# A change to a kernel

A Trainium2 kernel in Tile. Each change is traced through the code before it is run; then its result is given, and at the end why.

## The inputs

From the reference program:

~~~python
D_MODEL = 2048
BATCH = 1
SEQ = 256
DEPTH = 1
D_MIX = D_MODEL
RET_HEADS = 8
RET_DK = 128
RET_DV = 128
RET_QK_WIDTH = RET_HEADS * RET_DK
RET_WIDTH = RET_HEADS * RET_DV
RET_CHUNK = 128
SWA_HEADS = 16
SWA_KV_HEADS = 2
SWA_HEAD_DIM = 64
SWA_WIDTH = SWA_HEADS * SWA_HEAD_DIM
SWA_KV_WIDTH = SWA_KV_HEADS * SWA_HEAD_DIM
WINDOW = 128
MEM_LEN = 256
XA_HEADS = 4
XA_HEAD_DIM = D_MODEL // XA_HEADS
D_FF = 5632
ROPE_THETA = 10000.0
EPS = 1e-6
IN_SIZES = [RET_QK_WIDTH, RET_QK_WIDTH, RET_WIDTH, RET_WIDTH, SWA_WIDTH, SWA_KV_WIDTH, SWA_KV_WIDTH]
IN_COLS = sum(IN_SIZES)
IN_SPLITS = [int(v) for v in np.cumsum(IN_SIZES)[:-1]]
kernel_name = "hymba_retention_swa_macaron_block"
_drawn_inputs = setup_inputs
def setup_inputs(seed: int = 0) -> dict:
    key = jax.random.key(seed)
    ks = jax.random.split(key, 24)
    f32 = jnp.float32
    L, D = DEPTH, D_MODEL
    def w(k, shape, fan_in):
        return jax.random.normal(k, shape, f32) * (fan_in ** -0.5)
    def gain(k, shape):
        return 1.0 + 0.02 * jax.random.normal(k, shape, f32)
    return {
        "x": jax.random.normal(ks[0], (BATCH, SEQ, D), f32),
        "mem": jax.random.normal(ks[1], (BATCH, MEM_LEN, D), f32),
        "ffn1_norm": gain(ks[2], (L, D)),
        "ffn1_w_gate": w(ks[3], (L, D, D_FF), D),
        "ffn1_w_up": w(ks[4], (L, D, D_FF), D),
        "ffn1_w_down": w(ks[5], (L, D_FF, D), D_FF),
        "mix_norm": gain(ks[6], (L, D)),
        "w_in": w(ks[7], (L, D, IN_COLS), D),
        "ret_gn_gain": gain(ks[8], (L, RET_WIDTH)),
        "swa_sinks": 0.5 * jax.random.normal(ks[9], (L, SWA_HEADS), f32),
        "w_out": w(ks[10], (L, D_MIX, D), D_MIX),
        "xa_norm": gain(ks[11], (L, D)),
        "mem_norm": gain(ks[12], (L, D)),
        "xa_wq": w(ks[13], (L, D, D), D),
        "xa_wkv": w(ks[14], (L, D, 2 * D), D),
        "xa_wo": w(ks[15], (L, D, D), D),
        "ffn2_norm": gain(ks[16], (L, D)),
        "ffn2_w_gate": w(ks[17], (L, D, D_FF), D),
        "ffn2_w_up": w(ks[18], (L, D, D_FF), D),
        "ffn2_w_down": w(ks[19], (L, D_FF, D), D_FF),
        "final_norm": gain(ks[20], (D,)),
    }
def setup_inputs(seed=0):
    import zlib
    import numpy as np
    out = dict(_drawn_inputs(seed))
    spreads = {}
    factors = {'ffn1_norm': 5.414,
     'mix_norm': 3.41,
     'ret_gn_gain': 7.801,
     'swa_sinks': 62.656,
     'xa_norm': 8.0,
     'mem_norm': 8.0,
     'ffn2_norm': 7.964,
     'final_norm': 8.242}
    for name, (base, spread) in spreads.items():
        noise = np.random.default_rng([zlib.crc32(name.encode()), seed]).standard_normal(out[name].shape)
        drawn = base * np.exp(spread * noise) if base else spread * noise
        out[name] = __import__('jax').numpy.asarray(drawn.astype(out[name].dtype))
    for name, factor in factors.items():
        out[name] = (out[name] * factor).astype(out[name].dtype)
    return out
~~~

## The kernel

This version passes the check below. Parts that the changes do not touch are left out, as marked.

~~~python
import math
from contextlib import ExitStack
import numpy as np
import concourse.bass as bass
import concourse.tile as tile
from concourse import mybir
from concourse.masks import make_identity
from concourse._compat import with_exitstack
F32 = mybir.dt.float32
F32R = mybir.dt.float32r
AF = mybir.ActivationFunctionType
ALU = mybir.AluOpType
AX = mybir.AxisListType
P = 128
S = 256
D = 2048
DFF = 5632
KD = D // P
RH = 8
SH = 16
EPS = 1e-6
NEG = -3.0e38
C_COSR, C_SINR, C_COSS, C_SINS, C_MASK, C_END = 0, 256, 512, 640, 768, 1024
G_FFN1, G_MIX, G_XA, G_MEM, G_FFN2, G_GN = 0, 16, 32, 48, 64, 80
LOOKAHEAD = 3
AHEAD = 4
TAIL = 4
WARM = 9
FIRST = 16
TURN = 6
SWA_EVERY = 5
@with_exitstack
def decoder_block(ctx: ExitStack, tc: tile.TileContext, a: dict, out: bass.AP):
    nc = tc.nc
    const = ctx.enter_context(tc.tile_pool(name="const", bufs=1))
    wpool = ctx.enter_context(tc.tile_pool(name="wpool", bufs=4))
    work = ctx.enter_context(tc.tile_pool(name="work", bufs=1))
    small = ctx.enter_context(tc.tile_pool(name="small", bufs=8))
    dram = ctx.enter_context(tc.tile_pool(name="dram", bufs=4, space=bass.MemoryType.DRAM))
    ps_acc = ctx.enter_context(tc.tile_pool(name="ps_acc", bufs=2, space=bass.MemoryType.PSUM))
    ps_tmp = ctx.enter_context(tc.tile_pool(name="ps_tmp", bufs=4, space=bass.MemoryType.PSUM))
    uid = [0]
    def nm(s):
        uid[0] += 1
        return f"{s}_{uid[0]}"
    def blk(dt=F32R):
        return work.tile([P, 4, 2, S], dt, tag="blk", name=nm("blk"), bufs=13)
    def t2k(dt=F32):
        return work.tile([P, 512], dt, tag="t2k", name=nm("t2k"), bufs=7)
    def tmp_ps(dt=F32):
        return ps_tmp.tile([P, 512], dt, tag="tmp", name=nm("tmp"))
    def sm(n, tag="sm"):
        return small.tile([P, n], F32, tag=tag, name=nm(tag))
    def copy(dst, src, **kw):
        return nc.scalar.activation(dst, src, AF.Copy, **kw)
    def halves(hi, lo, src):
        copy(hi, src)
        nc.vector.tensor_tensor(lo, src, hi, ALU.subtract)
    hT = [const.tile([P, 4, S], F32, tag=f"h{b}", name=f"h{b}") for b in range(4)]
    gains = const.tile([P, 88], F32, tag="gains", name="gains")
    ident = const.tile([P, P], F32, tag="ident", name="ident")
    identr = const.tile([P, P], F32R, tag="identr", name="identr")
    ctab = const.tile([P, C_END], F32, tag="ctab", name="ctab")
    sinks = const.tile([P, SH], F32, tag="sinks", name="sinks")
    mhalf = const.tile([P, 4], F32, tag="mhalf", name="mhalf")
    nc.scalar.dma_start(hT[0][:, :1, :], a["x"][:P, :1, :])
    nc.scalar.dma_start(gains, a["gains"])
    make_identity(nc, ident)
    nc.vector.memset(mhalf, -0.5)
    nc.vector.tensor_copy(identr, ident)
    ones = const.tile([P, 1], F32, tag="ones", name="ones")
    nc.vector.memset(ones, 1.0)
    warm = tmp_ps()
    for _ in range(WARM):
        nc.tensor.matmul(warm[:, :P], ident, ident, start=True, stop=True)
    st = {}
    units = []
    tasks = []
    clock = [0]
    def later(delay, fn):
        tasks.append((clock[0] + delay, len(tasks), fn))
    def when(ready, delay, fn):
        def attempt():
            if ready():
                fn()
            else:
                later(1, attempt)
        later(delay, attempt)
    def order(after, ins):
        tc.add_manual_dep(
            ins, after.name,
            mybir.DependencyInfo(mybir.DependencyClass.NoSync, mybir.DependencyReason.DATA),
            reason="program order",
        )
    anchored = (mybir.EngineType.PE, mybir.EngineType.Activation, mybir.EngineType.DVE)
    seen = [0, {}]
    def look():
        known = nc.cur_bb.bb.instructions
        for ins in known[seen[0] :]:
            seen[1][ins.engine] = ins
        seen[0] = len(known)
        return dict(seen[1])
    def run(x):
        tasks.remove(x)
        last = look()
        at = seen[0]
        x[2]()
        for ins in nc.cur_bb.bb.instructions[at:]:
            if ins.engine in anchored and ins.engine in last:
                order(last[ins.engine], ins)
    def run_due():
        while True:
            due = [x for x in tasks if x[0] <= clock[0]]
            if not due:
                return
            run(min(due, key=lambda x: (x[0], x[1])))
    def run_until(ready):
        while not ready():
            run(min(tasks, key=lambda x: (x[0], x[1])))
    class Unit:
        def __init__(self, w, index, n, lhs, done, blocks, per_half=False, pair=False):
            self.w, self.n, self.lhs, self.done = w[2 * index : 2 * index + 2] if pair else w[index], n, lhs, done
            self.blocks, self.per_half, self.pair = list(blocks), per_half, pair
            self.then = None
            units.append(self)
        def steps(self):
            per = 1024 // self.n
            out = [
                (self, b, range(i * per, (i + 1) * per), b if self.pair else b * (4 // per) + i)
                for b in self.blocks
                for i in range(4 // per)
            ]
            return [x + (i == 0, i == len(out) - 1) for i, x in enumerate(out)]
    def together():
        units[-2].then = units[-1]
# ... lines 136 to 148 left out
    def load(w, piece, count):
        wf = wpool.tile([P, 2, 1024], F32, tag="wf", name=nm("wf"), bufs=3)
        nc.sync.dma_start(wf[:, :count, :], w[piece : piece + count].rearrange("c p n -> p c n"))
        return [wf[:, i, :] for i in range(count)]
    def load_pair(w, piece):
        wf = wpool.tile([P, 2, 1024], F32, tag="wf", name=nm("wf"), bufs=3)
        nc.sync.dma_start(wf, w[:, piece].rearrange("f p n -> p f n"))
        v = wf.rearrange("p f (k n) -> p k f n", n=S)
        return [v[:, 2 * i : 2 * i + 2] for i in range(2)]
    def split(wf, n, parts, after=None):
        wh, wl = (wpool.tile([P, 1024], F32R, tag=x, name=nm(x)) for x in ("wh", "wl"))
# ... lines 160 to 170 left out
        return [x.rearrange("p (k n) -> p k n", n=n) for x in (wh, wl)]
    def pin(engines=None):
        prev = {}
        for ins in nc.cur_bb.bb.instructions:
            if engines is not None and ins.engine not in engines:
                continue
            if ins.engine in prev:
                order(prev[ins.engine], ins)
            prev[ins.engine] = ins
    def run_stream():
# ... lines 181 to 183 left out
        for i in range(0, FIRST, 4):
            if i == 0:
                both, dst = [], []
                for u, _, _, piece, _, _ in steps[:2]:
                    wf = wpool.tile([P, 2, 1024], F32, tag="wf", name=nm("wf"), bufs=3)
# ... lines 189 to 202 left out
        def fetch(upto):
            while len(loaded) < min(upto, len(steps)):
                at = len(loaded)
                u, piece = steps[at][0], steps[at][3]
                if u.pair:
                    loaded.extend(load_pair(u.w, piece))
                else:
                    two = at + 1 < len(steps) and steps[at + 1][0] is u and steps[at + 1][3] == piece + 1
                    loaded.extend(load(u.w, piece, 1 + two))
        def prepare(upto):
            fetch(upto)
            while nxt[0] < min(upto, len(steps)):
                at = nxt[0]
                if at == 0:
                    ready[at] = split(loaded[at], steps[at][0].n, 2, lambda k: n1.some(0, [hT[0][:, k : k + 1, :]], k))
                else:
                    ready[at] = split(loaded[at], steps[at][0].n, 2 if at < 4 else 1)
                nxt[0] += 1
        def by_tokens(u, acc, x, wh, wl, ks, t, first, last):
            ts = slice(t * P, (t + 1) * P)
            o = acc[:, t, : u.n]
            for i, k in enumerate(ks):
                three(
                    o, x[:, k, 0, ts], x[:, k, 1, ts], wh[:, i, :], wl[:, i, :],
                    first and i == 0, last and i == len(ks) - 1,
                )
        held = []
        for at, (u, b, ks, _, first, last) in enumerate(steps):
# ... lines 231 to 242 left out
            if first:
                u.acc = [ps_acc.tile([P, 2, 512], F32, tag="acc", name=nm("acc"))] * 2
                if u.per_half:
                    u.acc[1] = ps_acc.tile([P, 2, 512], F32, tag="acc", name=nm("acc"))
            wh, wl = ready.pop(at)
            if at == 0:
                for i, k in enumerate(ks):
                    for t in range(2):
                        by_tokens(u, u.acc[t], x, wh[:, i : i + 1, :], wl[:, i : i + 1, :], [k], t, first and i == 0, False)
            else:
                for t in range(2):
                    y = (u, u.acc[t], x, wh, wl, ks, t, first, last)
                    if u.per_half and t == 1 and at >= len(steps) - TAIL:
                        held.append(y)
                    else:
                        by_tokens(*y)
            clock[0] += 1
            if last:
                if u.per_half:
                    u.done(u.acc[0], 0)
                    for y in held:
                        by_tokens(*y)
                    u.done(u.acc[1], 1)
                else:
                    u.done(u.acc[0])
        run_until(lambda: not tasks)
        pin([mybir.EngineType.SP])
    def turn(src):
        tp = [tmp_ps() for _ in range(2)]
        for kk in range(4):
            for t in range(2):
                nc.tensor.transpose(
                    tp[kk // 2][:, (kk % 2) * S + t * P : (kk % 2) * S + (t + 1) * P], src(t, kk), ident
                )
        return tp
    def split_turned(tp, gcol):
        x = blk()
        for b in range(2):
            v = tp[b].rearrange("p (k s) -> p k s", k=2)
            if gcol is None:
                ks = slice(2 * b, 2 * b + 2)
                halves(x[:, ks, 0, :], x[:, ks, 1, :], v)
            else:
                gained(x[:, 2 * b : 2 * b + 2], v, gcol + 2 * b)
        return x
    def gained(x, v, gcol):
        for k in range(v.shape[1]):
            g = gains[:, gcol + k : gcol + k + 1]
            copy(x[:, k, 0, :], v[:, k, :], scale=g)
            nc.vector.scalar_tensor_tensor(x[:, k, 1, :], v[:, k, :], g, x[:, k, 0, :], ALU.mult, ALU.subtract)
    class Norm:
        def __init__(self, gcol, name, delay, spread=False):
            self.gcol, self.delay, self.spreads = gcol, delay, spread
            self.blocks = {}
            self.rs = const.tile([P, 2], F32, tag=name, name=name)
            self.sums = self.rows = None
            self.left = 4
            self.ready = False
        def block(self, b, src):
            self.some(b, src, 0)
        def some(self, b, src, k):
            if b not in self.blocks:
                self.blocks[b] = blk()
            x = self.blocks[b]
            for v in src:
                gained(x[:, k : k + v.shape[1]], v, self.gcol + 4 * b + k)
                k += v.shape[1]
        def stat(self, src):
            for v in src:
                for k in range(0, v.shape[1], 2):
                    y = t2k()
                    nc.scalar.activation(y.rearrange("p (k s) -> p k s", k=2), v[:, k : k + 2, :], AF.Square)
                    if self.sums is None:
                        self.sums = y
                    else:
                        nc.vector.tensor_tensor(self.sums, self.sums, y, ALU.add)
            self.left -= 1
            if self.left == 0:
                later(self.delay, self.finish)
        def finish(self):
            x = self.sums
            nc.vector.tensor_tensor(x[:, :S], x[:, :S], x[:, S:], ALU.add)
            tp = tmp_ps()
            for t in range(2):
                nc.tensor.matmul(tp[:, t : t + 1], x[:, t * P : (t + 1) * P], ones, start=True, stop=True)
            ms = sm(2, "ms")
            nc.vector.tensor_scalar(ms, tp[:, :2], 1.0 / D, EPS, ALU.mult, ALU.add)
            nc.gpsimd.tensor_tensor(self.rs, ms, mhalf[:, :2], ALU.pow)
            self.ready = True
            if self.spreads:
                later(3, self.spread)
        def spread(self):
            rep = t2k()[:, :S]
            for t in range(2):
                nc.vector.tensor_scalar(rep[:, t * P : (t + 1) * P], ones.broadcast_to([P, P]), self.rs[:, t : t + 1], None, ALU.mult)
            def turned():
                tp = tmp_ps()
                for t in range(2):
                    ts = slice(t * P, (t + 1) * P)
                    nc.tensor.transpose(tp[:, ts], rep[:, ts], ident)
                self.rows = work.tile([P, S], F32, tag="rows", name=nm("rows"), bufs=1)
                copy(self.rows, tp[:, :S])
            later(2, turned)
        def scale(self, t):
            return self.rs[:, t : t + 1]
        def spread_over(self, x):
            run_until(lambda: self.rows is not None)
            r = self.rows.rearrange("p (o s) -> p o s", o=1).broadcast_to([P, 2, S])
            nc.vector.tensor_tensor(x, x, r, ALU.mult)
    def squares_of(x):
        return x if len(x.shape) == 4 else x.rearrange("p (q g j) -> p q g j", q=4, g=4)
    def cross(src, then, delay=TURN):
        z = work.tile([P, 2, 512], F32, tag="t4k", name=nm("t4k"), bufs=2)
        for t, v in enumerate(src):
            nc.vector.transpose(z[:, t, :].rearrange("p (g q j) -> p q g j", g=4, q=4), squares_of(v))
        box = dram.tile([2 * P, 512], F32, tag="box", name=nm("box"))
        def write():
            nc.sync.dma_start(box.rearrange("(t p) n -> p t n", t=2), z)
        def read():
            far = box.rearrange("(i r) (g n) -> g r i n", r=32, g=4)
            for g in range(4):
                nc.gpsimd.dma_start(z[32 * g : 32 * g + 32].rearrange("p t (i n) -> p (t i) n", i=4), far[g])
        later(1, write)
        later(2, read)
        later(delay, lambda: then([z[:, t, :].rearrange("p (i q j) -> p q i j", i=4, q=4) for t in range(2)]))
    def halves_of(out, x):
        for t in range(2):
            hi, lo = (x[:, :, c, t * P : (t + 1) * P].rearrange("p q (a j) -> p q a j", a=4) for c in range(2))
            halves(hi, lo, out[t])
        return x
    def three(o, ah, al, bh, bl, start, stop):
        nc.tensor.matmul(o, ah, bh, start=start, stop=False)
        nc.tensor.matmul(o, ah, bl, start=False, stop=False)
        nc.tensor.matmul(o, al, bh, start=False, stop=stop)
    def to_h(w, lhs, factor, blocks, norm=None, then=None):
        def done(acc, b):
            def add(out):
                for t in range(2):
                    v = hT[b][:, :, t * P : (t + 1) * P].rearrange("p q (a j) -> p q a j", a=4)
                    nc.vector.tensor_tensor(v, v, out[t], ALU.add)
                if norm is not None:
                    norm.block(b, [hT[b]])
                    norm.stat([hT[b]])
                if then is not None:
                    then(b)
            if factor == 1.0:
                cross([acc[:, t, :] for t in range(2)], add)
            else:
                s = [t2k() for _ in range(2)]
                for t in range(2):
                    copy(s[t], acc[:, t, :], scale=factor)
                cross(s, add)
        for b in range(4):
            Unit(w, b, 512, lhs, lambda acc, b=b: done(acc, b), blocks, pair=True)
# ... lines 397 to 400 left out
        def gate_done(b):
            def done(acc):
                assert norm.ready
                gated[b] = [t2k() for _ in range(2)]
                for t in range(2):
                    nc.scalar.activation(gated[b][t], acc[:, t, :], AF.Silu, scale=norm.scale(t))
            return done
        def up_done(b):
            def done(acc):
                s = gated.pop(b)
                for t in range(2):
                    nc.vector.scalar_tensor_tensor(s[t], acc[:, t, :], norm.scale(t), s[t], ALU.mult, ALU.mult)
                def made(out):
                    acts[b] = halves_of(out, blk())
                cross(s, made)
            return done
# ... lines 417 to 424 left out
    for b in range(4):
# ... lines 426 to 429 left out
        later(4 * b + 2 * (b < 3), lambda b=b: n1.stat([hT[b]]))
    def load_x(b, lo, hi):
        nc.sync.dma_start(hT[b][:, lo:hi, :], a["x"][b * P : (b + 1) * P, lo:hi, :])
    def load_tables():
        nc.sync.dma_start(ctab, a["ctab"])
        nc.sync.dma_start(sinks, a["sinks"])
    later(24, load_tables)
    nmix = Norm(G_MIX, "nmix", 3, spread=True)
    def near_mix(b):
        if b == 0:
            st["dmat"] = blk(F32).rearrange("p k c s -> p (k c) s")
            nc.sync.dma_start(st["dmat"], a["dmat"].rearrange("p (n s) -> p n s", n=RH))
    def ffn1_down(g, acts, fbs):
        if g == 0:
            to_h(a["ffn1_w_down"], acts, 0.5, fbs)
        else:
            to_h(a["ffn1_w_down"], acts, 0.5, fbs, nmix, near_mix)
    ffn(n1, a["ffn1_w_gate"], a["ffn1_w_up"], ffn1_down)
    mixT = {}
    def rope(x, t, nh, dst):
        c, s1, s2 = (
            ctab[:, at + t * 64 : at + t * 64 + w].rearrange("p (o d) -> p o d", o=1).broadcast_to([P, nh, w])
            for at, w in ((C_COSS, 64), (C_SINS, 32), (C_SINS + 32, 32))
        )
        r = t2k()[:, : nh * 64].rearrange("p (n d) -> p n d", n=nh)
        nc.vector.tensor_tensor(r[:, :, :32], x[:, :, 32:], s1, ALU.mult)
        nc.vector.tensor_tensor(r[:, :, 32:], x[:, :, :32], s2, ALU.mult)
        nc.vector.tensor_tensor(x, x, c, ALU.mult)
        nc.vector.tensor_tensor(dst, x, r, ALU.add)
    def scaled(acc, t, n, norm):
        x = t2k()
        copy(x[:, :n], acc[:, t, :n], scale=norm.scale(t))
        return x
    def skv_done(acc):
        box = blk().rearrange("p k c s -> p (k c s)")
        st["k"] = box[:, :1024].rearrange("p (g c s) -> p g c s", g=2, c=2)
        st["v"] = box[:, 1024:1536].rearrange("p (t c d) -> p t c d", t=2, c=2)
        kd = []
        for t in range(2):
            x = scaled(acc, t, 256, nmix)
            halves(st["v"][:, t, 0, :], st["v"][:, t, 1, :], x[:, P:S])
            r = t2k()[:, :S].rearrange("p (g c d) -> p g c d", g=2, c=2)
            rope(x[:, :P].rearrange("p (g d) -> p g d", g=2), t, 2, r[:, :, 0, :])
            nc.vector.tensor_copy(r[:, :, 1, :], r[:, :, 0, :])
            kd.append(r)
        def turned():
            tp = tmp_ps()
            for g in range(2):
                for t in range(2):
                    nc.tensor.transpose(
                        tp[:, g * S + t * P : g * S + (t + 1) * P], kd[t][:, g, :, :].rearrange("p c d -> p (c d)"),
                        ident,
                    )
            halves(st["k"][:, :, 0, :], st["k"][:, :, 1, :], tp.rearrange("p (g s) -> p g s", g=2))
        later(4, turned)
    def swa_group(g, t, heads, q, probs):
        nh = len(heads)
        nkey = (t + 1) * P
        per = S // nkey
        s = t2k()
        sv3 = s.rearrange("p (n k) -> p n k", n=nh)
        mask = ctab[:, C_MASK + S - nkey : C_MASK + S].rearrange("p (o k) -> p o k", o=1).broadcast_to([P, per, nkey])
        for b in range(2):
            ps = tmp_ps().rearrange("p (n c k) -> p n c k", n=per, c=2)
            for n in range(per):
                nc.tensor.matmul(
                    ps[:, n, :, :], q[:, heads[b * per + n], t * P : (t + 1) * P], st["k"][:, g, :, :nkey],
                    start=True, stop=True,
                )
            sb = sv3[:, b * per : (b + 1) * per, :]
            nc.vector.scalar_tensor_tensor(sb, ps[:, :, 0, :], 64 ** -0.5, mask, ALU.mult, ALU.add)
            nc.vector.scalar_tensor_tensor(sb, ps[:, :, 1, :], 64 ** -0.5, sb, ALU.mult, ALU.add)
        h0 = g * 8 + heads[0]
        sk = sinks[:, h0 : h0 + nh]
        m, nmx, den, es = (sm(4, x)[:, :nh] for x in ("m", "nmx", "den", "es"))
        nc.vector.tensor_reduce(m, sv3, AX.X, ALU.max)
        nc.vector.tensor_tensor(m, m, sk, ALU.max)
        nc.vector.tensor_scalar(nmx, m, -1.0, None, ALU.mult)
        nc.vector.tensor_tensor(es, sk, m, ALU.subtract)
        for n in range(nh):
            nc.scalar.activation(sv3[:, n, :], sv3[:, n, :], AF.Exp, bias=nmx[:, n : n + 1], accum_out=den[:, n : n + 1])
        nc.scalar.activation(es, es, AF.Exp)
        nc.vector.tensor_tensor(den, den, es, ALU.add)
        nc.vector.reciprocal(den, den)
        nc.vector.tensor_tensor(
            sv3, sv3, den.rearrange("p (n o) -> p n o", o=1).broadcast_to([P, nh, nkey]), ALU.mult
        )
        def second():
            tp = tmp_ps()
            for n in range(4):
                nc.tensor.transpose(tp[:, n * P : (n + 1) * P], s[:, n * P : (n + 1) * P], ident)
            tv = tp.rearrange("p (n b s) -> p n b s", n=nh, b=t + 1)
            if not probs:
                if t == 0:
                    probs.append([t2k(F32R).rearrange("p (n s) -> p n s", n=4) for _ in range(2)])
                else:
                    x = blk().rearrange("p k c s -> p k (c s)").rearrange("p k (n s) -> p k n s", n=4)
                    probs.extend([x[:, 2 * kb, :, :], x[:, 2 * kb + 1, :, :]] for kb in range(2))
            ns = slice(heads[0] % 4, heads[0] % 4 + nh)
            for kb in range(t + 1):
                hi, lo = probs[kb]
                halves(hi[:, ns, :], lo[:, ns, :], tv[:, :, kb, :])
            if ns.stop == 4:
                later(4, lambda: swa_values(g, t, heads[-1] // 4, probs))
        later(5, second)
    def swa_values(g, t, u, probs):
        o = tmp_ps()
        for odd in range(2):
            od = o[:64, odd * S : (odd + 1) * S]
            for kb in range(t + 1):
                ph, pl = (x[:, odd::2, :] for x in probs[kb])
                vh, vl = (st["v"][:, kb, c, g * 64 : (g + 1) * 64] for c in range(2))
                three(od, vh, vl, ph, pl, kb == 0, kb == t)
        x = st["swa"][g][:, 2 * u : 2 * u + 2, :, t * P : (t + 1) * P]
        for odd in range(2):
            rows = slice(odd * 64, odd * 64 + 64)
            halves(x[rows, :, 0, :], x[rows, :, 1, :], o[:64, odd * S : (odd + 1) * S].rearrange("p (k s) -> p k s", k=2))
        st["swa_left"] -= 1
        if st["swa_left"] == 0:
            mixT[2], mixT[3] = st["swa"]
    def sq_done(g):
        def done(acc):
            if g == 0:
                st["swa"] = [blk() for _ in range(2)]
                st["swa_left"] = 8
            z = blk().rearrange("p k c s -> p (k c s)").rearrange("p (t n c d) -> p t n c d", t=2, n=8, c=2)
            q = blk().rearrange("p k c s -> p (k c) s")
            for t in range(2):
                x = scaled(acc, t, 512, nmix)
                r = t2k().rearrange("p (n d) -> p n d", n=8)
                rope(x.rearrange("p (n d) -> p n d", n=8), t, 8, r)
                halves(z[:, t, :, 0, :], z[:, t, :, 1, :], r)
            def turned(b):
                for n in (4 * b, 4 * b + 2):
                    tp = tmp_ps(F32R)
                    for i in range(2):
                        for t in range(2):
                            nc.tensor.transpose(
                                tp[:, i * S + t * P : i * S + (t + 1) * P],
                                z[:, t, n + i, :, :].rearrange("p c d -> p (c d)"), identr,
                            )
                    copy(q[:, n : n + 2, :], tp.rearrange("p (n s) -> p n s", n=2))
                probs = []
                for t, heads, p in (
                    (0, range(4 * b, 4 * b + 4), []),
                    (1, range(4 * b, 4 * b + 2), probs),
                    (1, range(4 * b + 2, 4 * b + 4), probs),
                ):
                    st["swa_at"] = max(st.get("swa_at", 0) + SWA_EVERY, clock[0] + 1)
                    later(st["swa_at"] - clock[0], lambda t=t, heads=tuple(heads), p=p: swa_group(g, t, heads, q, p))
            later(5, lambda: turned(0))
            later(6, lambda: turned(1))
        return done
    def rqk_done(g, which):
        def done(acc):
            def finish(out):
                if "rot" not in st:
                    st["rot"] = ctab[:, C_COSR : C_COSR + 512].rearrange("p (c s) -> p c s", c=2)
                    nmix.spread_over(st["rot"])
                if which == 0:
                    st["qk"] = blk(F32)
                qk = st["qk"]
                for t in range(2):
                    x = out[t]
                    cos, sin = (
                        st["rot"][:, c, t * P : (t + 1) * P].rearrange("p (o a j) -> p o a j", o=1, a=4)
                        .broadcast_to([P, 4, 4, 32]) for c in range(2)
                    )
                    r = squares_of(t2k())
                    nc.vector.tensor_tensor(r[:64], x[64:], sin[64:], ALU.mult)
                    nc.vector.tensor_tensor(r[64:], x[:64], sin[:64], ALU.mult)
                    nc.vector.tensor_tensor(x, x, cos, ALU.mult)
                    dst = qk[:, :, which, t * P : (t + 1) * P].rearrange("p q (a j) -> p q a j", a=4)
                    nc.vector.tensor_tensor(dst, x, r, ALU.add)
                if which == 1:
                    for i in range(4):
                        later(4 + i // 2, lambda i=i: ret_scores(g, i, qk))
            cross([acc[:, t, :] for t in range(2)], finish)
        return done
    def ret_scores(g, i, qk):
        ps = tmp_ps()
        nc.tensor.matmul(ps[:, :S], qk[:, i, 1, :P], qk[:, i, 0, :], start=True, stop=True)
        nc.tensor.matmul(ps[:, S : S + P], qk[:, i, 1, P:], qk[:, i, 0, P:], start=True, stop=True)
        sT = t2k()
        dm = st["dmat"][:, g * 4 + i, :]
        nc.vector.tensor_tensor(sT[:, :S], ps[:, :S], dm, ALU.mult)
        nc.vector.tensor_tensor(sT[:, S : S + P], ps[:, S : S + P], dm[:, :P], ALU.mult)
        st["sT", g, i] = sT
    def rv_done(g):
        def done(acc):
            v = [scaled(acc, t, 512, nmix) for t in range(2)]
            st["ret"] = v
            def half(t):
                o = tmp_ps()
                for i in range(4):
                    sT = st["sT", g, i]
                    cols = slice(i * P, (i + 1) * P)
                    if t == 0:
                        nc.tensor.matmul(o[:, cols], sT[:, :P], v[0][:, cols], start=True, stop=True)
                    else:
                        nc.tensor.matmul(o[:, cols], sT[:, P:S], v[0][:, cols], start=True, stop=False)
                        nc.tensor.matmul(o[:, cols], sT[:, S : S + P], v[1][:, cols], start=False, stop=True)
                mv = sm(8, "mv")
                rs = sm(4, "gnr")
                ve = sm(4, "gnv")
                for i in range(4):
                    bs = sm(6, "bs")
                    nc.vector.bn_stats(bs, o[:, i * P : (i + 1) * P])
                    nc.vector.bn_aggr(mv[:, 2 * i : 2 * i + 2], bs)
                mv3 = mv.rearrange("p (n c) -> p n c", c=2)
                nc.vector.tensor_scalar(ve, mv3[:, :, 1], EPS, None, ALU.add)
                nc.gpsimd.tensor_tensor(rs, ve, mhalf, ALU.pow)
                for i in range(4):
                    cols = slice(i * P, (i + 1) * P)
                    nc.vector.tensor_scalar(
                        v[t][:, cols], o[:, cols], mv[:, 2 * i : 2 * i + 1], rs[:, i : i + 1],
                        ALU.subtract, ALU.mult,
                    )
            later(4, lambda: half(1))
            later(5, lambda: half(0))
        return done
    def rg_done(g):
        def done(acc):
            ret = st["ret"]
            for t in range(2):
                sg = t2k()
                nc.scalar.activation(sg, acc[:, t, :], AF.Silu, scale=nmix.scale(t))
                nc.vector.tensor_tensor(ret[t], ret[t], sg, ALU.mult)
            def turned():
                tp = turn(lambda t, kk: ret[t][:, kk * P : (kk + 1) * P])
                mixT[g] = split_turned(tp, G_GN + 4 * g)
            later(3, turned)
        return done
    Unit(a["w_in_skv"], 0, 256, nmix.blocks, skv_done, range(4))
    for g in range(2):
        Unit(a["w_in_sq"], g, 512, nmix.blocks, sq_done(g), range(4))
        if g == 0:
            together()
    for g in range(2):
        for which in range(2):
            Unit(a["w_in_rqk"], which * 2 + g, 512, nmix.blocks, rqk_done(g, which), range(4), pair=True)
# ... lines 671 to 673 left out
    nmem = Norm(G_MEM, "nmem", 4)
    keys, vals, xo = {}, {}, {}
    def mem_block(b):
        if b % 2 == 0:
            st["mem"] = blk(F32).rearrange("p k c s -> p (k c) s")
        m = st["mem"][:, 4 * (b % 2) : 4 * (b % 2) + 4, :]
        nc.sync.dma_start(m, a["mem"][b * P : (b + 1) * P])
        def made():
            nmem.block(b, [m])
            nmem.stat([m])
        later(3, made)
    def out_done(b):
        nxa.stat([hT[b]])
        if b == 0:
            for b in range(4):
                later(1 + 4 * b, lambda b=b: mem_block(b))
    to_h(a["w_out"], mixT, 1.0, (2, 3, 0, 1), None, out_done)
    def k_done(i):
        put = put_done(nmem, keys, i)
        def done(acc):
            put(acc)
            if i == 0:
                for b in range(4):
                    later(2 + 3 * b, lambda b=b: nxa.block(b, [hT[b]]))
        return done
    def put_done(norm, dst, i, then=None):
        def done(acc):
            s = [scaled(acc, t, 512, norm) for t in range(2)]
            def made(out):
                dst[i] = halves_of(out, blk())
                if then is not None:
                    later(1, then)
            cross(s, made)
        return done
    def v_done(i):
        def done(acc):
            v = blk().rearrange("p k c s -> p (k c s)").rearrange("p (c t n) -> p c t n", c=2, t=2)
            for t in range(2):
                copy(v[:, 0, t, :], acc[:, t, :], scale=nmem.scale(t))
                nc.vector.scalar_tensor_tensor(
                    v[:, 1, t, :], acc[:, t, :], nmem.scale(t), v[:, 0, t, :], ALU.mult, ALU.subtract
                )
            vals[i] = v
            later(2, lambda: values(i))
        return done
    for i in range(4):
        Unit(a["xa_wk"], i, 512, nmem.blocks, k_done(i), range(4), pair=True)
    xscale = 512 ** -0.5
    queries, probs_of = {}, {}
    def attend(i):
        q, k = queries[i], keys[i]
        ps = tmp_ps()
        for t in range(2):
            ts = slice(t * P, (t + 1) * P)
            for d in range(4):
                three(
                    ps[:, t * S : (t + 1) * S], q[:, d, 0, ts], q[:, d, 1, ts], k[:, d, 0, :], k[:, d, 1, :],
                    d == 0, d == 3,
                )
        m, den = sm(2, "xm"), sm(2, "xden")
        p = t2k()
        nc.vector.tensor_reduce(m, ps.rearrange("p (t k) -> p t k", t=2), AX.X, ALU.max)
        nc.vector.tensor_scalar(m, m, -xscale, None, ALU.mult)
        for t in range(2):
            nc.scalar.activation(
                p[:, t * S : (t + 1) * S], ps[:, t * S : (t + 1) * S], AF.Exp,
                bias=m[:, t : t + 1], scale=xscale, accum_out=den[:, t : t + 1],
            )
        nc.vector.reciprocal(den, den)
        for t in range(2):
            ts = slice(t * S, (t + 1) * S)
            nc.vector.tensor_scalar(p[:, ts], p[:, ts], den[:, t : t + 1], None, ALU.mult)
        def probs():
            tq = tmp_ps()
            for mt in range(2):
                for t in range(2):
                    nc.tensor.transpose(
                        tq[:, mt * S + t * P : mt * S + (t + 1) * P], p[:, t * S + mt * P : t * S + (mt + 1) * P], ident
                    )
            if i % 2 == 0:
                st["probs"] = blk().rearrange("p k c s -> p k (c s)")
            probs_of[i] = [st["probs"][:, 2 * (i % 2) + c, :] for c in range(2)]
            halves(*probs_of[i], tq)
        later(3, probs)
    def values(i):
        v = vals[i]
        ph, pl = probs_of[i]
        o = [tmp_ps() for _ in range(2)]
        for d in range(4):
            ds = slice(d * P, (d + 1) * P)
            for mt in range(2):
                ms = slice(mt * S, (mt + 1) * S)
                three(
                    o[d // 2][:, (d % 2) * S : (d % 2) * S + S], v[:, 0, mt, ds], v[:, 1, mt, ds],
                    ph[:, ms], pl[:, ms], mt == 0, mt == 1,
                )
        xo[i] = split_turned(o, None)
    for i in range(4):
        Unit(a["xa_wq"], i, 512, nxa.blocks, put_done(nxa, queries, i, lambda i=i: attend(i)), range(4), pair=True)
    for i in range(4):
        Unit(a["xa_wv"], i, 512, nmem.blocks, v_done(i), range(4))
    n2 = Norm(G_FFN2, "n2", 4)
    to_h(a["xa_wo"], xo, 1.0, range(4), n2, lambda b: begin_ffn2(b))
    units[-3].then, units[-4].then = None, units[-3]
    h = []
    parts = const.tile([P, 2, 5], F32, tag="parts", name="parts")
    frs = const.tile([P, 2], F32, tag="frs", name="frs")
    fgain = {}
    def turn_h(b):
        if b == 0:
            h.extend(blk(F32).rearrange("p k c s -> p (k c s)") for _ in range(2))
        def made(out):
            for t in range(2):
                copy(squares_of(h[t][:, b * 512 : (b + 1) * 512]), out[t])
        cross([hT[b][:, :, t * P : (t + 1) * P].rearrange("p q (a j) -> p q a j", a=4) for t in range(2)], made)
    def squares(part, src):
        junk = t2k()
        nc.scalar.activation(junk[:, : src.shape[-1]], src, AF.Square, accum_out=part)
    def ffn2_down(g, acts, fbs):
        for nb in range(4):
            if g == 0:
                Unit(a["ffn2_w_down"], nb, 512, acts, lambda acc, nb=nb: first_down(nb, acc), fbs)
            elif nb < 3:
                Unit(a["ffn2_w_down"], nb, 512, acts, lambda acc, nb=nb: last_down(nb, acc), fbs)
            else:
                Unit(a["ffn2_w_down"], nb, 512, acts, very_last, fbs, per_half=True)
    def add_down(acc, t, at, width, a0=0):
        hs = h[t][:, at : at + width]
        nc.vector.scalar_tensor_tensor(hs, acc[:, t, a0 : a0 + width], 0.5, hs, ALU.mult, ALU.add)
        return hs
    def first_down(nb, acc):
        for t in range(2):
            add_down(acc, t, nb * 512, 512)
    def last_down(nb, acc):
        for b in (2, 3) if nb == 2 else (nb,):
            fgain[b] = t2k()
            nc.sync.dma_start(fgain[b], a["final_norm"][:, b * 512 : (b + 1) * 512].broadcast_to([P, 512]))
        for t in range(2):
            hs = add_down(acc, t, nb * 512, 512)
            squares(parts[:, t, nb : nb + 1], hs)
            nc.vector.tensor_tensor(hs, hs, fgain[nb], ALU.mult)
# ... lines 815 to 818 left out
        rs = frs[:, t : t + 1]
# ... lines 820 to 833 left out
    def begin_ffn2(b):
        if b == 3:
            for b in range(4):
                later(19 + 16 * b, lambda b=b: turn_h(b))
# ... lines 838 to 866 left out
def _pieces(w, n):
    k = 1024 // n
    return w.reshape(w.shape[0] // (k * P), k, P, w.shape[1] // n, n).transpose(3, 0, 2, 1, 4).reshape(
        w.shape[1] // n, -1, P, 1024
    )
def _turned(x):
    return x.T.reshape(4, 4, P, S).transpose(0, 2, 1, 3).reshape(4 * P, 4, S)
def kernel(**inputs):
# ... lines 875 to 899 left out
    aps = {
        k[3:]: nc.dram_tensor(k, v.shape, mybir.dt.from_np(v.dtype), kind="ExternalInput").ap()
        for k, v in arrays.items()
    }
    out = nc.dram_tensor("out", (S, D), F32, kind="ExternalOutput").ap()
# ... lines 905 to 909 left out
~~~

## The check

Each version is built for the chip and then run in the instruction-level simulator with its race detector on. The run must end, and the outputs must be finite and agree with the reference within bounds. A version can fail by a data race, a semaphore race, a deadlock, NaN or inf, wrong values, a read of memory that it has not written, or a refusal by the build. The simulator fills memory that was never written with NaN and refuses most reads of bytes that still belong to an earlier tile. Tile gives a tile its slot at its first write; tiles of one tag take their slots in the order in which the code first writes them, while other ready work may be reordered; a deadlock over slots is found when the kernel is built.

## Change 1, to the kernel above

~~~diff
--- before.py
+++ after.py
@@ -44,7 +44,7 @@
         uid[0] += 1
         return f"{s}_{uid[0]}"
     def blk(dt=F32R):
-        return work.tile([P, 4, 2, S], dt, tag="blk", name=nm("blk"), bufs=13)
+        return work.tile([P, 4, 2, S], dt, tag="blk", name=nm("blk"), bufs=12)
     def t2k(dt=F32):
         return work.tile([P, 512], dt, tag="t2k", name=nm("t2k"), bufs=7)
     def tmp_ps(dt=F32):
@@ -59,7 +59,6 @@
     hT = [const.tile([P, 4, S], F32, tag=f"h{b}", name=f"h{b}") for b in range(4)]
     gains = const.tile([P, 88], F32, tag="gains", name="gains")
     ident = const.tile([P, P], F32, tag="ident", name="ident")
-    identr = const.tile([P, P], F32R, tag="identr", name="identr")
     ctab = const.tile([P, C_END], F32, tag="ctab", name="ctab")
     sinks = const.tile([P, SH], F32, tag="sinks", name="sinks")
     mhalf = const.tile([P, 4], F32, tag="mhalf", name="mhalf")
@@ -67,7 +66,6 @@
     nc.scalar.dma_start(gains, a["gains"])
     make_identity(nc, ident)
     nc.vector.memset(mhalf, -0.5)
-    nc.vector.tensor_copy(identr, ident)
     ones = const.tile([P, 1], F32, tag="ones", name="ones")
     nc.vector.memset(ones, 1.0)
     warm = tmp_ps()
@@ -267,23 +265,11 @@
                     u.done(u.acc[0])
         run_until(lambda: not tasks)
         pin([mybir.EngineType.SP])
-    def turn(src):
-        tp = [tmp_ps() for _ in range(2)]
-        for kk in range(4):
-            for t in range(2):
-                nc.tensor.transpose(
-                    tp[kk // 2][:, (kk % 2) * S + t * P : (kk % 2) * S + (t + 1) * P], src(t, kk), ident
-                )
-        return tp
-    def split_turned(tp, gcol):
+    def split_turned(tp):
         x = blk()
         for b in range(2):
-            v = tp[b].rearrange("p (k s) -> p k s", k=2)
-            if gcol is None:
-                ks = slice(2 * b, 2 * b + 2)
-                halves(x[:, ks, 0, :], x[:, ks, 1, :], v)
-            else:
-                gained(x[:, 2 * b : 2 * b + 2], v, gcol + 2 * b)
+            ks = slice(2 * b, 2 * b + 2)
+            halves(x[:, ks, 0, :], x[:, ks, 1, :], tp[b].rearrange("p (k s) -> p k s", k=2))
         return x
     def gained(x, v, gcol):
         for k in range(v.shape[1]):
@@ -352,7 +338,7 @@
     def squares_of(x):
         return x if len(x.shape) == 4 else x.rearrange("p (q g j) -> p q g j", q=4, g=4)
     def cross(src, then, delay=TURN):
-        z = work.tile([P, 2, 512], F32, tag="t4k", name=nm("t4k"), bufs=2)
+        z = work.tile([P, 2, 512], F32, tag="t4k", name=nm("t4k"), bufs=4)
         for t, v in enumerate(src):
             nc.vector.transpose(z[:, t, :].rearrange("p (g q j) -> p q g j", g=4, q=4), squares_of(v))
         box = dram.tile([2 * P, 512], F32, tag="box", name=nm("box"))
@@ -482,14 +468,23 @@
                     )
             halves(st["k"][:, :, 0, :], st["k"][:, :, 1, :], tp.rearrange("p (g s) -> p g s", g=2))
         later(4, turned)
-    def swa_group(g, t, heads, q, probs):
+    def swa_group(g, t, heads, q):
         nh = len(heads)
         nkey = (t + 1) * P
         per = S // nkey
         s = t2k()
         sv3 = s.rearrange("p (n k) -> p n k", n=nh)
         mask = ctab[:, C_MASK + S - nkey : C_MASK + S].rearrange("p (o k) -> p o k", o=1).broadcast_to([P, per, nkey])
-        for b in range(2):
+        if t == 1:
+            ps = tmp_ps().rearrange("p (n k) -> p n k", n=nh)
+            for n in range(nh):
+                for c in range(2):
+                    nc.tensor.matmul(
+                        ps[:, n, :], q[:, heads[n], P:], st["k"][:, g, c, :], start=c == 0, stop=c == 1
+                    )
+            mask = ctab[:, C_MASK : C_MASK + S].rearrange("p (o k) -> p o k", o=1).broadcast_to([P, nh, S])
+            nc.vector.scalar_tensor_tensor(sv3, ps, 64 ** -0.5, mask, ALU.mult, ALU.add)
+        for b in range(0 if t == 1 else 2):
             ps = tmp_ps().rearrange("p (n c k) -> p n c k", n=per, c=2)
             for n in range(per):
                 nc.tensor.matmul(
@@ -514,24 +509,37 @@
         nc.vector.tensor_tensor(
             sv3, sv3, den.rearrange("p (n o) -> p n o", o=1).broadcast_to([P, nh, nkey]), ALU.mult
         )
-        def second():
-            tp = tmp_ps()
-            for n in range(4):
-                nc.tensor.transpose(tp[:, n * P : (n + 1) * P], s[:, n * P : (n + 1) * P], ident)
-            tv = tp.rearrange("p (n b s) -> p n b s", n=nh, b=t + 1)
-            if not probs:
+        return s
+    def swa_pair(g, t, groups, q):
+        ss = []
+        def group(heads):
+            ss.append(swa_group(g, t, heads, q))
+            if len(ss) == 2:
+                cross(ss, second)
+        def second(out):
+            x = blk().rearrange("p k c s -> p k (c s)").rearrange("p k (n s) -> p k n s", n=4)
+            for j in range(2):
+                y = out[j]
                 if t == 0:
-                    probs.append([t2k(F32R).rearrange("p (n s) -> p n s", n=4) for _ in range(2)])
+                    halves(*(x[:, 2 * j + c].rearrange("p n (a j) -> p n a j", a=4) for c in range(2)), y)
                 else:
-                    x = blk().rearrange("p k c s -> p k (c s)").rearrange("p k (n s) -> p k n s", n=4)
-                    probs.extend([x[:, 2 * kb, :, :], x[:, 2 * kb + 1, :, :]] for kb in range(2))
-            ns = slice(heads[0] % 4, heads[0] % 4 + nh)
-            for kb in range(t + 1):
-                hi, lo = probs[kb]
-                halves(hi[:, ns, :], lo[:, ns, :], tv[:, :, kb, :])
-            if ns.stop == 4:
-                later(4, lambda: swa_values(g, t, heads[-1] // 4, probs))
-        later(5, second)
+                    for kb in range(2):
+                        halves(
+                            *(
+                                x[:, 2 * kb + c, 2 * j : 2 * j + 2, :].rearrange("p n (a j) -> p n a j", a=4)
+                                for c in range(2)
+                            ),
+                            y[:, kb::2],
+                        )
+            pairs = [[x[:, 2 * kb, :, :], x[:, 2 * kb + 1, :, :]] for kb in range(2)]
+            if t == 0:
+                for j in range(2):
+                    later(3 + j, lambda j=j: swa_values(g, t, groups[j][-1] // 4, pairs[j : j + 1]))
+            else:
+                later(3, lambda: swa_values(g, t, groups[0][-1] // 4, pairs))
+        for heads in groups:
+            st["swa_at"] = max(st.get("swa_at", 0) + SWA_EVERY, clock[0] + 1)
+            later(st["swa_at"] - clock[0], lambda heads=heads: group(heads))
     def swa_values(g, t, u, probs):
         o = tmp_ps()
         for odd in range(2):
@@ -540,45 +548,37 @@
                 ph, pl = (x[:, odd::2, :] for x in probs[kb])
                 vh, vl = (st["v"][:, kb, c, g * 64 : (g + 1) * 64] for c in range(2))
                 three(od, vh, vl, ph, pl, kb == 0, kb == t)
+        if g not in st["swa"]:
+            st["swa"][g] = blk()
         x = st["swa"][g][:, 2 * u : 2 * u + 2, :, t * P : (t + 1) * P]
         for odd in range(2):
             rows = slice(odd * 64, odd * 64 + 64)
             halves(x[rows, :, 0, :], x[rows, :, 1, :], o[:64, odd * S : (odd + 1) * S].rearrange("p (k s) -> p k s", k=2))
         st["swa_left"] -= 1
         if st["swa_left"] == 0:
-            mixT[2], mixT[3] = st["swa"]
+            mixT[2], mixT[3] = st["swa"][0], st["swa"][1]
     def sq_done(g):
         def done(acc):
             if g == 0:
-                st["swa"] = [blk() for _ in range(2)]
+                st["swa"] = {}
                 st["swa_left"] = 8
-            z = blk().rearrange("p k c s -> p (k c s)").rearrange("p (t n c d) -> p t n c d", t=2, n=8, c=2)
             q = blk().rearrange("p k c s -> p (k c) s")
+            rs = [t2k() for _ in range(2)]
             for t in range(2):
                 x = scaled(acc, t, 512, nmix)
-                r = t2k().rearrange("p (n d) -> p n d", n=8)
-                rope(x.rearrange("p (n d) -> p n d", n=8), t, 8, r)
-                halves(z[:, t, :, 0, :], z[:, t, :, 1, :], r)
-            def turned(b):
-                for n in (4 * b, 4 * b + 2):
-                    tp = tmp_ps(F32R)
-                    for i in range(2):
-                        for t in range(2):
-                            nc.tensor.transpose(
-                                tp[:, i * S + t * P : i * S + (t + 1) * P],
-                                z[:, t, n + i, :, :].rearrange("p c d -> p (c d)"), identr,
-                            )
-                    copy(q[:, n : n + 2, :], tp.rearrange("p (n s) -> p n s", n=2))
-                probs = []
-                for t, heads, p in (
-                    (0, range(4 * b, 4 * b + 4), []),
-                    (1, range(4 * b, 4 * b + 2), probs),
-                    (1, range(4 * b + 2, 4 * b + 4), probs),
-                ):
-                    st["swa_at"] = max(st.get("swa_at", 0) + SWA_EVERY, clock[0] + 1)
-                    later(st["swa_at"] - clock[0], lambda t=t, heads=tuple(heads), p=p: swa_group(g, t, heads, q, p))
-            later(5, lambda: turned(0))
-            later(6, lambda: turned(1))
+                rope(x.rearrange("p (n d) -> p n d", n=8), t, 8, rs[t].rearrange("p (n d) -> p n d", n=8))
+            def turned(out):
+                for t in range(2):
+                    for odd in range(2):
+                        hi, lo = (
+                            q[64 * c : 64 * c + 64, odd::2, t * P : (t + 1) * P].rearrange("p n (a j) -> p n a j", a=4)
+                            for c in range(2)
+                        )
+                        halves(hi, lo, out[t][64 * odd : 64 * odd + 64])
+                swa_pair(g, 0, (range(0, 4), range(4, 8)), q)
+                for b in range(2):
+                    swa_pair(g, 1, (range(4 * b, 4 * b + 2), range(4 * b + 2, 4 * b + 4)), q)
+            cross(rs, turned)
         return done
     def rqk_done(g, which):
         def done(acc):
@@ -655,10 +655,18 @@
                 sg = t2k()
                 nc.scalar.activation(sg, acc[:, t, :], AF.Silu, scale=nmix.scale(t))
                 nc.vector.tensor_tensor(ret[t], ret[t], sg, ALU.mult)
-            def turned():
-                tp = turn(lambda t, kk: ret[t][:, kk * P : (kk + 1) * P])
-                mixT[g] = split_turned(tp, G_GN + 4 * g)
-            later(3, turned)
+            def turned(out):
+                x = blk()
+                for t in range(2):
+                    for k in range(4):
+                        hi, lo = (
+                            x[:, k, c, t * P : (t + 1) * P].rearrange("p (a j) -> p a j", a=4) for c in range(2)
+                        )
+                        g1 = gains[:, G_GN + 4 * g + k : G_GN + 4 * g + k + 1]
+                        copy(hi, out[t][:, k], scale=g1)
+                        nc.vector.scalar_tensor_tensor(lo, out[t][:, k], g1, hi, ALU.mult, ALU.subtract)
+                mixT[g] = x
+            cross(ret, turned)
         return done
     Unit(a["w_in_skv"], 0, 256, nmix.blocks, skv_done, range(4))
     for g in range(2):
@@ -743,18 +751,17 @@
         for t in range(2):
             ts = slice(t * S, (t + 1) * S)
             nc.vector.tensor_scalar(p[:, ts], p[:, ts], den[:, t : t + 1], None, ALU.mult)
-        def probs():
-            tq = tmp_ps()
-            for mt in range(2):
-                for t in range(2):
-                    nc.tensor.transpose(
-                        tq[:, mt * S + t * P : mt * S + (t + 1) * P], p[:, t * S + mt * P : t * S + (mt + 1) * P], ident
-                    )
-            if i % 2 == 0:
-                st["probs"] = blk().rearrange("p k c s -> p k (c s)")
-            probs_of[i] = [st["probs"][:, 2 * (i % 2) + c, :] for c in range(2)]
-            halves(*probs_of[i], tq)
-        later(3, probs)
+        def probs(out):
+            w = blk().rearrange("p k c s -> p k (c s)")
+            for j in range(2):
+                probs_of[i - 1 + j] = [w[:, 2 * j + c, :] for c in range(2)]
+                for t in range(2):
+                    hi, lo = (x.rearrange("p (m t a j) -> p t m a j", m=2, t=2, a=4)[:, t] for x in probs_of[i - 1 + j])
+                    halves(hi, lo, out[j][:, 2 * t : 2 * t + 2])
+        if i % 2 == 0:
+            st["p"] = p
+        else:
+            cross([st["p"], p], probs)
     def values(i):
         v = vals[i]
         ph, pl = probs_of[i]
@@ -767,7 +774,7 @@
                     o[d // 2][:, (d % 2) * S : (d % 2) * S + S], v[:, 0, mt, ds], v[:, 1, mt, ds],
                     ph[:, ms], pl[:, ms], mt == 0, mt == 1,
                 )
-        xo[i] = split_turned(o, None)
+        xo[i] = split_turned(o)
     for i in range(4):
         Unit(a["xa_wq"], i, 512, nxa.blocks, put_done(nxa, queries, i, lambda i=i: attend(i)), range(4), pair=True)
     for i in range(4):
~~~

### Trace

1. Hunks in order.
 - `blk` goes from 13 to 12 bufs.
 - `identr` and its copy are removed.
 - `turn` is removed. `split_turned` loses `gcol`.
 - `t4k` goes from 2 to 4 bufs.
 - `swa_group`: for t == 1, scores accumulate over c in one PSUM tile. It now returns `s`.
 - `swa_pair` replaces `second`, using `cross` and one `blk` for the probabilities.
 - `swa_values` creates `st["swa"][g]` at first use.
 - `sq_done` drops `z` and the PE transposes. It crosses `rs` and splits into `q`.
 - `rg_done` crosses `ret` and applies the gain per k.
 - `attend` crosses two probability tiles at once.
 - `values` calls `split_turned(o)`.

2. Space. A `blk` is 4·2·256·4 = 8192 bytes per partition, and one is removed. A `t4k` is 2·512·4 = 4096 bytes, and two are added, 8192 in all. `identr` gives back 512. The net is 512 bytes less, so SBUF space closes.

3. Removed names. `identr` was read only in the old `turned(b)` of `sq_done`, which is gone. `turn` was read only in `rg_done`, which now crosses. The one printed caller left for `split_turned` is `values`, with one argument. No dangling name shows in the printed lines.

4. What does `cross` deliver? The DVE transpose writes z[32i+j', g, q, r'] = v[32i+r', q, g, j']. The box is reread as "(i r) (g n) -> g r i n", so partition 32g+j' receives, for each i, the 128 values (q, r'). The result is out[t][c, q, i, j] = v_t[32i+j, 128q+c], a full 128x128 transpose of each column block. The readback is a DMA issued after the write of `box`, and Tile tracks both `box` and z. Each new source is 512 wide: `ss`, `rs`, `ret` and `p` all fit.

5. Scores at t == 1. `heads` has 2 entries, and `ps` is [P, 2, 256] fp32, exactly one 2 KiB bank. For n=0, c=0 starts and c=1 adds. Then n=1, c=0 starts and clears the bank's bits. Is the sum of n=0 lost? The Trainium skill's PSUM page says the bits are cleared and not the data, and n=0 takes no further matmul. The groups run in sequence, so nothing is lost. Contraction is over 128 partitions: q holds hi in 0-63 and lo in 64-127, while k is duplicated by `r[:, :, 1, :]`. The total is (qh+ql)(kh+kl), and the [P, 2, 256] mask fits. At t == 0 the old loop runs unchanged.

6. Probabilities at t == 0: `ss[j]` has columns (n 4, key 128), so out[j] is [key, n, 4, 32]. It goes into x[:, 2j+c], [P, 4, 128] split as (a j). `pairs[j:j+1]` picks it, with u = 3//4 = 0 and 7//4 = 1. At t == 1: columns are (n 2, key 256), so block 2n+kb, and `y[:, kb::2]` takes both heads of key block kb. These land in x[:, 2kb+c, 2j:2j+2]. For b=1 the heads are 4,5 and 6,7, and u = 5//4 = 1. Four heads fill n = 0..3. Indices agree with the `odd::2` reader.

7. `st["swa"]`. The eight calls of `swa_values` are, per g, two at t=0 and two at t=1, hence 4·2 = 8, matching `swa_left`. Each g writes k 0..3, both token halves, and both row halves. Both dictionary entries exist by the eighth call, so this place is sound.

8. `attend`. `p` columns are (t, mt, 128), block 2t+mt, so `out[j][:, 2t:2t+2]` is [P, m 2, 4, 32]. The target view "(m t a j) -> p t m a j" at [:, t] has column m·256+t·128+token, the layout that `values` reads with `ms`. With i=1, `probs_of[0]` and `probs_of[1]` are written. Timing: let the last `xa_wq` unit end at clock T. Its cross takes 6, attend comes at T+7, and probs at T+13. `values(2)` follows 24 steps of `xa_wv` plus 2, T+26. `values(0)` near T+10 needs only the pair from i=1, finished 16 steps earlier. All are present.

9. `rg_done`. out[t][:, k] is [P, 4, 32] in SBUF and hi is in SBUF from partition 0. The pointer scalar `g1` also starts at 0. Start partitions agree, and column block k matches gain k.

10. `sq_done` indices. Block q of out[t] covers heads 2q and 2q+1. Partition 64·odd+d is dimension d of head 2q+odd. The target q[64c : 64c+64, odd::2, ...] is [64, 4, 4, 32] for four heads. The values and shapes are correct.

11. Are the operands of that split legal? `halves` issues `nc.vector.tensor_tensor(lo, src, hi, ALU.subtract)`. The source is `out[t][64 * odd : 64 * odd + 64]`, a slice of z, allocated from `work`, so SBUF. `hi` is q[0:64], also SBUF.
 - odd = 0: src starts at partition 0, hi at 0, lo at 64. Inputs agree; only the output is elsewhere.
 - odd = 1: src starts at 64, hi at 0. The two SBUF inputs differ, in quadrants 2 and 0.
 The Trainium skill's VectorE page states that the compiler back end compares the start partitions of the SBUF inputs of `tensor_tensor` and refuses with NCC_IBIR297 when they differ. This occurs in the first trip with odd = 1, t = 0, g = 0, and four times over the kernel.

12. Does the same form stand elsewhere, which would question the rule? `swa_values` calls `halves` with hi at 64 and source `o[:64]`, but `o` is a PSUM tile, so only one SBUF input exists. `finish` in `rqk_done` reads `x[64:]` with `sin[64:]`, starts equal. Neither mixes SBUF starts. The automatic waits that Tile places against the related hang order later DVE instructions; they do not move the operand's start, so the refusal is untouched.

13. Slot pressure on `t2k`: a first `s` of a pair is held about `SWA_EVERY` = 5 clocks until the cross. The old `second` held it 5 clocks too. `rs` adds a short-lived pair. Exact overlap with four `sT` tiles and `v` depends on left-out stream lines, so a slot deadlock is neither shown nor excluded.

14. Weighing. Layouts, PSUM groups and counts in the new paths agree. The `halves` call in `sq_done` with odd = 1 has SBUF inputs at partitions 64 and 0, which is certain on every schedule and is met while building for the chip. A `t2k` deadlock is only possible. The forecast is a build refusal.

Verdict before the run: the build refuses it (chance of passing: 10 in 100).

### Result

The version deadlocked.

~~~text
DeadlockException: Deadlock detected!
Tile blk_1520_9139 (needed by I-9140, InstActivation from kernel.py::55) is waiting for a slot of tag 'blk' of pool 'work' (bufs=12); all of that tag's slots are held by blk_1308_7868, blk_1321_7955, blk_1340_8054, blk_1353_8142, blk_1402_8415, blk_1410_8474, blk_1414_8501, blk_1424_8548, blk_1433_8613, blk_1442_8674, blk_1468_8829, blk_1494_8984.
If the tiles on a line above must be live at the same time, raise bufs= for their tag or give some of them another tag.
  line 912, in kernel: with tile.TileContext(nc) as tc:
~~~

## Trying a fix

The message says `blk_1520` finds all 12 `blk` slots held. Its first write is the `copy` at line 55. Unit counts fit query 0: an eight-step `put_done` unit takes 26 names (20 weight tiles, `acc`, two `t2k`, `t4k`, `box`, `blk`), and 1442, 1468, 1494, 1520 are 26 apart. The holders are then likely four `nmem.blocks` (1308, 1321, 1340, 1353), four `nxa.blocks` (1402, 1410, 1424, 1433) and four `keys` (1414, 1442, 1468, 1494). The `xa_wv` units still read `nmem.blocks`, `xa_wq` still reads `nxa.blocks`, and no key is freed before its `attend`. Query 0 is a thirteenth, so `bufs=12` set the fault off. The repair must supply 8192 bytes. Two `t4k` slots give exactly that, provided at most two crosses overlap.

~~~diff
--- before.py
+++ after.py
@@ -45,5 +45,5 @@
         return f"{s}_{uid[0]}"
     def blk(dt=F32R):
-        return work.tile([P, 4, 2, S], dt, tag="blk", name=nm("blk"), bufs=12)
+        return work.tile([P, 4, 2, S], dt, tag="blk", name=nm("blk"), bufs=13)
     def t2k(dt=F32):
         return work.tile([P, 512], dt, tag="t2k", name=nm("t2k"), bufs=7)
@@ -339,5 +339,5 @@
         return x if len(x.shape) == 4 else x.rearrange("p (q g j) -> p q g j", q=4, g=4)
     def cross(src, then, delay=TURN):
-        z = work.tile([P, 2, 512], F32, tag="t4k", name=nm("t4k"), bufs=4)
+        z = work.tile([P, 2, 512], F32, tag="t4k", name=nm("t4k"), bufs=2)
         for t, v in enumerate(src):
             nc.vector.transpose(z[:, t, :].rearrange("p (g q j) -> p q g j", g=4, q=4), squares_of(v))
~~~

Thirteen slots hold the live set, and space is 512 bytes below the passing kernel. The new risk is `t4k`: unit crosses last 6 clocks and come 8 apart, attention-pair crosses come 10 apart, and the `probs` cross meets one query cross, so two slots should do. Left-out scheduling could break that count. The differing SBUF start partitions of step 11 are unchanged and may now show as a refusal, which is the main doubt. Chance of passing: 62 in 100.

The patched version passed the check.

The run confirms that thirteen `blk` and two `t4k` slots suffice in the simulator; the patched version was not run on a chip. The patch cures the fault and adds no manual dependency; with two slots, each cross takes its slot from the second one before it. It gives up the two extra `t4k` slots and the saved `blk`, so a third overlapping cross must wait; the PE transposes stay replaced. Whether thirteen `blk` and four `t4k` slots would also fit in SBUF was not tried. The holders were inferred from unit counts, called likely. "Unit crosses last 6 clocks and come 8 apart" holds for the `xa_wk` and `xa_wq` units; a `to_h` unit over `fbs` has a length that `fbs` sets, and the `Unit` calls behind `up_done` are left out, so the printed lines do not give the spacing of those crosses. The refusal feared from step 11 did not appear.

## Why change 1 failed

The rule that decides the case comes from the message: tiles of one tag that must be live together need as many `bufs`. Before the change, `bufs=13` held the three sets of four and the first query exactly, with no slot to spare. The changed hunks shorten lives in the retention, sliding-window and probability code, but none ends the life of a norm block or a key before `queries[0]` is written. The space stays closed because 12·8192 + 4·4096 and 13·8192 + 2·4096 are both 114,688 bytes.

On a chip. The build stops while the instructions are being ordered, so no program exists and nothing reaches a chip.

The trace in hindsight. Step 2 took the first changed line, `bufs=12`, as a byte sum only and did not count live `blk` tiles. Step 13 looked for slot pressure on `t2k` alone and put the doubt on unseen lines. The printed `Unit` calls for `xa_wk`, `xa_wq` and `xa_wv` were enough for the count.

Step 11 forecast a certain refusal of `halves(hi, lo, out[t][64 * odd : 64 * odd + 64])`. The inputs do start at 64 and 0, but step 11 assumed that this check applies NCC_IBIR297. The patched version keeps the line and passes, so the check does not refuse it. The Trainium skill's VectorE page says that the compiler back end does, and the pass settles nothing about the chip. Step 12 inherited the error where it calls the refusal untouched, and step 14 where it calls it certain; step 14 also named a `t2k` deadlock as the only slot risk.

To carry over. When a change lowers `bufs` of a shared tag, list by phase every tile of that tag whose last reader is still to come, and add the tile being written; here the peak was three norm and key sets of four plus the first query. A refusal rule of the compiler back end should be forecast only if the check is known to apply it.
